# A change to a kernel

A Trainium2 kernel in Tile. Each change is traced through the code before it is run; then its result is given, and at the end why.

## The inputs

From the reference program:

~~~python
D_MODEL = 1024
BATCH = 1
SEQ = 2048
DEPTH = 1
DEC_BATCH = 8
DEC_SEQ = 16
PAST_LEN = 1024
CHUNK = 64
D_MIX = D_MODEL
D_POOL = D_MIX // 4
D_GMLP = (D_MIX - D_POOL) // 2
D_CONV = D_MIX - D_POOL - D_GMLP
POOL_WINDOWS = (2, 4, 8, 16)
N_POOL_GROUPS = len(POOL_WINDOWS)
POOL_GROUP = D_POOL // N_POOL_GROUPS
POOL_CTX = max(POOL_WINDOWS) - 1
GMLP_CHUNK = 128
GMLP_HEADS = 4
GMLP_HEAD_DIM = D_GMLP // GMLP_HEADS
CONV_WIDTH = 31
CONV_CTX = CONV_WIDTH - 1
COL_SIZES = (D_POOL, D_POOL, D_GMLP, D_GMLP, D_GMLP, D_CONV, D_CONV, D_CONV)
D_IN = sum(COL_SIZES)
SPLITS = tuple(int(s) for s in np.cumsum(COL_SIZES)[:-1])
ALPHA = (2 * DEPTH) ** 0.25
BETA = (8 * DEPTH) ** -0.25
LN_EPS = 1e-5
kernel_name = 'hybrid_pool_gmlp_conformer_stream_step'
_first_inputs = setup_inputs
_narrow_inputs = setup_inputs
~~~

The reference program's inputs, by name, type and shape:

~~~text
x_prompt: float32 [1, 2048, 1024]
x_sample: float32 [8, 16, 1024]
state_pool: float32 [1, 8, 15, 256]
state_conv: float32 [1, 8, 30, 384]
w_in: float32 [1, 1024, 2816]
pool_w: float32 [1, 4, 64, 64]
pool_scale: float32 [1, 256]
gmlp_ln_g: float32 [1, 384]
gmlp_ln_b: float32 [1, 384]
gmlp_w: float32 [1, 4, 128, 128]
gmlp_b: float32 [1, 4, 128]
conv_w: float32 [1, 31, 384]
conv_b: float32 [1, 384]
conv_ln_g: float32 [1, 384]
conv_ln_b: float32 [1, 384]
conv_pw_w: float32 [1, 384, 384]
conv_pw_b: float32 [1, 384]
w_out: float32 [1, 1024, 1024]
b_out: float32 [1, 1024]
ln_g: float32 [1, 1024]
ln_b: float32 [1, 1024]
~~~

## The kernel

This version passes the check below.

~~~python
import heapq
from contextlib import ExitStack
import concourse.bass as bass
import concourse.tile as tile
from concourse import mybir
from concourse._compat import with_exitstack
from concourse.masks import make_identity
F32 = mybir.dt.float32
F32R = mybir.dt.float32r
AF = mybir.ActivationFunctionType
ALU = mybir.AluOpType
D = 1024
P = 128
KT = D // P
SEQ = 2048
NB, TS = 8, 16
NTILE = SEQ // P + 1
POOLC, CONVC = 15, 30
TAPS = 31
ALPHA = 2.0 ** 0.25
EPS = 1e-5
COL = {"a": 0, "ga": 256, "u": 512, "v": 896, "gb": 1280, "c1": 1664, "c2": 2048, "gc": 2432}
GROUPS = [
    [("c2", 0), ("c1", 0), ("c2", 1)],
    [("c1", 1), ("c2", 2), ("c1", 2)],
    [("ga", 0), ("a", 0)],
    [("ga", 1), ("a", 1)],
    [("v", 0), ("v", 1), ("v", 2)],
    [("gb", 0), ("gb", 1), ("gb", 2)],
    [("u", 0), ("u", 1), ("u", 2)],
    [("gc", 0), ("gc", 1), ("gc", 2)],
]
BLOCKS = [list(range(0, 6)), list(range(6, 12)), list(range(12, 17))]
TMAX = 768
TAILQ = 9
RING, STAGE = 6, 4
START = 6.0
WARM = 8
STEP = 3.9
CST = {}
_n = 0
for _name, _w in [("cb", 3), ("clg", 3), ("clb", 3), ("pwb", 3), ("psc", 2), ("bs", 4), ("bss", 4),
                  ("invw", 2), ("mask", 2), ("cnt", 32), ("cw", 3 * TAPS)]:
    CST[_name] = (_n, _n + _w)
    _n += _w
NCST = _n
def splits(total):
    tiles = total // P
    n = -(-tiles // 3)
    out, t = [], 0
    for i in range(n):
        w = -(-(tiles - t) // (n - i))
        out.append((t * P, w * P))
        t += w
    return out
@with_exitstack
def encoder_kernel(ctx: ExitStack, tc: tile.TileContext, a):
    nc = tc.nc
    PS = bass.MemoryType.PSUM
    const = ctx.enter_context(tc.tile_pool(name="const", bufs=1))
    core = ctx.enter_context(tc.tile_pool(name="core", bufs=1))
    psm = ctx.enter_context(tc.tile_pool(name="psm", bufs=6, space=PS))
    pst = ctx.enter_context(tc.tile_pool(name="pst", bufs=2, space=PS))
    dram = ctx.enter_context(tc.tile_pool(name="dram", bufs=1, space=bass.MemoryType.DRAM))
    ctx.enter_context(tc.manual_schedule())
    class Clock:
        pe = START
        dve = 0.0
        seq = 0
    events, fill = [], []
    def after(us, fn):
        Clock.seq += 1
        heapq.heappush(events, (Clock.pe + us, Clock.seq, fn))
    def run_fill():
        while fill and Clock.dve < Clock.pe - 0:
            fill.pop(0)[1]()
    def drain(tag=None):
        while fill and (tag is None or any(t == tag for t, _ in fill)):
            fill.pop(0)[1]()
    def poll(us):
        Clock.pe += us
        while events and events[0][0] <= Clock.pe:
            heapq.heappop(events)[2]()
        run_fill()
    def flush():
        while events:
            heapq.heappop(events)[2]()
    class Vector:
        def __getattr__(self, name):
            fn = getattr(nc.vector, name)
            def call(*args, **kw):
                size = kw["in_"] if name.startswith("bn") else kw["out"] if "out" in kw else args[0]
                n = 1
                for d in size.shape[1:]:
                    n *= d
                over = 0.13 if name == "scalar_tensor_tensor" else 0.07
                Clock.dve += over + 1.05 * n / (1920 if name == "tensor_scalar" else 960)
                return fn(*args, **kw)
            return call
    vec = Vector()
    warm = const.tile([P, 1], F32, name="warm")
    nc.vector.memset(warm, 0.0)
    nc.scalar.activation(out=warm, in_=warm, func=AF.Silu)
    mhalf = const.tile([P, 1], F32, name="mhalf")
    nc.gpsimd.memset(mhalf, -0.5)
    ring = {}
    def split(hi, lo, src, then=None):
        nc.scalar.copy(hi, src)
        def low():
            vec.tensor_tensor(out=lo, in0=src, in1=hi.bitcast(F32), op=ALU.subtract)
            if then is not None:
                then()
        if ring.get("ready"):
            after(1.0, low)
        else:
            low()
    def stage():
        return core.tile([P, TMAX], F32, tag="stage", bufs=STAGE, name="stage")
    class Piece:
        def __init__(self, key, src, cols):
            self.key, self.n, self.cols = key, src.shape[1], cols
            self.st = stage()[:, :self.n * cols].rearrange("p (k c) -> p k c", k=self.n)
            nc.sync.dma_start(out=self.st, in_=src)
        def split(self, then=None):
            hi = core.tile([P, 2, 384], F32R, tag="whi", bufs=RING, name="whi")
            lo = core.tile([P, 2, 384], F32R, tag="wlo", bufs=RING, name="wlo")
            split(hi[:, :self.n, :self.cols], lo[:, :self.n, :self.cols], self.st, then)
            ring.setdefault(self.key, []).append((hi, lo))
    def wslice(key, k, c0, n):
        hi, lo = ring[key][k // 2]
        return hi[:, k % 2, c0:c0 + n], lo[:, k % 2, c0:c0 + n]
    def mm3(outs, kdim=KT, hook=None):
        for k in range(kdim):
            for ps, lhs, rhs in outs:
                lh, ll = lhs(k)
                rh, rl = rhs(k)
                nc.tensor.matmul(ps, lh, rh, start=(k == 0), stop=False)
                nc.tensor.matmul(ps, lh, rl, start=False, stop=False)
                nc.tensor.matmul(ps, ll, rh, start=False, stop=(k == kdim - 1))
            if hook is not None:
                hook(k)
            poll(sum(3 * (o[0].shape[-1] / 2400 + 0.0025) for o in outs))
        Clock.dve = max(Clock.dve, Clock.pe)
    gofs = []
    o = 0
    for g in GROUPS:
        gofs.append(o)
        o += len(g) * P * KT
    def w_in(key, g):
        w = len(GROUPS[g]) * P
        v = a["w_in"][:, gofs[g]:gofs[g] + KT * w].rearrange("p (k c) -> p k c", k=KT)
        return [lambda k0=k0: Piece(key, v[:, k0:k0 + 2, :], w) for k0 in range(0, KT, 2)]
    xhi = [None] * (KT // 2)
    xlo = [None] * (KT // 2)
    class XRow:
        def __init__(self, b, k, mid=None):
            self.k, self.T = k, len(BLOCKS[b]) * P
            t0 = BLOCKS[b][0] * P
            self.st = stage()[:, :self.T]
            src = a["xT"][k * P:(k + 1) * P, t0:t0 + self.T]
            if mid is None:
                nc.sync.dma_start(out=self.st, in_=src)
            else:
                nc.sync.dma_start(out=self.st[:, :384], in_=src[:, :384])
                mid()
                nc.sync.dma_start(out=self.st[:, 384:], in_=src[:, 384:])
        def split(self, then=None, halves=False):
            kp, h = divmod(self.k, 2)
            if h == 0:
                xhi[kp] = core.tile([P, 2, TMAX], F32R, tag=f"xhi{kp}", name=f"xhi{kp}")
                xlo[kp] = core.tile([P, 2, TMAX], F32R, tag=f"xlo{kp}", name=f"xlo{kp}")
            for t in (slice(0, 384), slice(384, self.T)) if halves else (slice(0, self.T),):
                split(xhi[kp][:, h, t], xlo[kp][:, h, t], self.st[:, t], then)
    def xslice(k, t0, n):
        return xhi[k // 2][:, k % 2, t0:t0 + n], xlo[k // 2][:, k % 2, t0:t0 + n]
    wz = const.tile([P, 512], mybir.dt.bfloat16, name="wz")
    nc.gpsimd.memset(wz, 0.0)
    wps = pst.tile([P, 512], F32, tag="tr", name="wps")
    for _ in range(WARM):
        nc.tensor.matmul(wps, wz[:, 0:P], wz, start=True, stop=True)
    wg = w_in((0, 0), 0)
    wv = a["w_in"][:, 0:KT * 384].rearrange("p (k c) -> p k c", k=KT)
    w0 = stage().rearrange("p (k c) -> p k c", k=2)
    whi0 = core.tile([P, 2, 384], F32R, tag="whi", bufs=RING, name="whi")
    wlo0 = core.tile([P, 2, 384], F32R, tag="wlo", bufs=RING, name="wlo")
    ring[0, 0] = [(whi0, wlo0)]
    rows = []
    for k in range(2):
        rows.append(XRow(0, k, lambda k=k: nc.sync.dma_start(out=w0[:, k, :], in_=wv[:, k, :])))
    w1 = wg[1]()
    for k in range(2):
        nc.vector.tensor_copy(whi0[:, k, :], w0[:, k, :])
        nc.vector.tensor_tensor(out=wlo0[:, k, :], in0=w0[:, k, :], in1=whi0[:, k, :].bitcast(F32),
                                op=ALU.subtract)
        rows[k].split(halves=True)
    w1.split()
    for k in range(2, KT, 2):
        rows = [XRow(0, k), XRow(0, k + 1)]
        if k < 6:
            w1 = wg[k // 2 + 1]()
        for r in rows:
            r.split()
        if k < 6:
            w1.split()
    cst = const.tile([P, NCST], F32, name="cst")
    nc.sync.dma_start(out=cst, in_=a["cst"])
    def C(name, j=0, n=1):
        return cst[:, CST[name][0] + j:CST[name][0] + j + n]
    ident = const.tile([P, P], F32, name="ident")
    make_identity(nc, ident)
    cw = const.tile([P, 3 * TAPS], F32, name="cw")
    nc.vector.tensor_scalar_mul(cw, C("cw", 0, 3 * TAPS), 0.5)
    cp = ctx.enter_context(tc.tile_pool(name="convp", bufs=1))
    tmp_cm = tc.tile_pool(name="tmp", bufs=1, reuse_waits="tile")
    tmp = tmp_cm.__enter__()
    vg = tmp.tile([P, 384], F32, name="vg")
    vb = tmp.tile([P, 384], F32, name="vb")
    wst = tmp.tile([P, 4, P], F32, name="wst_c")
    wss = tmp.tile([P, 4, P], F32, name="wss_c")
    pw = tmp.tile([P, 2, P], F32, name="poolw")
    nc.gpsimd.memset(wss, 0.0)
    nc.gpsimd.memset(pw, 0.0)
    def load_v():
        nc.sync.dma_start(out=vg, in_=a["gmlp_ln_g"].partition_broadcast(P))
        nc.sync.dma_start(out=vb, in_=a["gmlp_ln_b"].partition_broadcast(P))
        nc.sync.dma_start(out=wst, in_=a["gw"])
    def load_pool():
        for j in range(2):
            for h in range(2):
                r = slice(h * 64, h * 64 + 64)
                nc.sync.dma_start(out=pw[r, j, r], in_=a["pool_w"][2 * j + h])
    def load_small():
        for i in range(NB):
            r = slice(i * TS, (i + 1) * TS)
            nc.sync.dma_start(out=wss[r, :, r], in_=a["gw"][0:TS, :, 0:TS])
    def keep_lower(w):
        nc.gpsimd.affine_select(out=w, in_=w, compare_op=ALU.is_ge, fill=0.0, base=0,
                                pattern=[[0, 4], [1, P]], channel_multiplier=-1)
    after(12, load_pool)
    after(32, load_v)
    after(45, lambda: keep_lower(wst))
    after(130, load_small)
    after(145, lambda: keep_lower(wss))
    mixd = [dram.tile([P, D], F32, name=f"mix{i}") for i in range(NTILE)]
    halo_a = const.tile([P, 2, POOLC], F32, name="halo_a")
    halo_c = const.tile([P, 3, CONVC], F32, name="halo_c")
    nc.gpsimd.memset(halo_a, 0.0)
    nc.gpsimd.memset(halo_c, 0.0)
    exts = cp.tile([P, 3, NB, CONVC + TS], F32, name="cexts")
    aexts = tmp.tile([P, 2, NB, POOLC + TS], F32, name="aexts")
    def load_states():
        for j in range(3):
            nc.sync.dma_start(out=exts[:, j, :, 0:CONVC], in_=a["state_conv"][j * P:(j + 1) * P])
        for j in range(2):
            nc.sync.dma_start(out=aexts[:, j, :, 0:POOLC], in_=a["state_pool"][j * P:(j + 1) * P])
    def double_states():
        nc.gpsimd.tensor_scalar(exts[:, :, :, 0:CONVC], exts[:, :, :, 0:CONVC], 2.0, 0.0,
                                op0=ALU.mult, op1=ALU.add)
    after(240, load_states)
    after(255, double_states)
    def stats(src, npiece, nm, then):
        st = const.tile([P, npiece, 6], F32, tag=f"st{npiece}", bufs=4, name=nm + "st")
        for i in range(npiece):
            vec.bn_stats(out=st[:, i, :], in_=src(i))
        mv = const.tile([P, 2], F32, tag="mv", bufs=4, name=nm + "mv")
        vec.bn_aggr(out=mv, in_=st.rearrange("p a b -> p (a b)"))
        def rest():
            r = rstd(mv, nm)
            after(1.2, lambda: then(*r))
        after(1.0, rest)
    def rstd(mv, nm):
        rs = const.tile([P, 1], F32, tag="rs", bufs=4, name=nm + "rs")
        nc.gpsimd.tensor_scalar(rs, mv[:, 1:2], 1.0, EPS, op0=ALU.mult, op1=ALU.add)
        nc.gpsimd.tensor_tensor(out=rs, in0=rs, in1=mhalf, op=ALU.pow)
        nm_ = const.tile([P, 1], F32, tag="nm", bufs=4, name=nm + "nm")
        nc.gpsimd.tensor_scalar(nm_, mv[:, 0:1], rs, -1.0, op0=ALU.mult, op1=ALU.mult)
        return rs, nm_
    def normalise(out, src, rs, nm_):
        nc.scalar.activation(out=out, in_=src, func=AF.Identity, scale=rs, bias=nm_)
    pwhi = const.tile([P, 3, 384], F32R, name="pwhi")
    pwlo = const.tile([P, 3, 384], F32R, name="pwlo")
    def load_pw():
        st = [stage()[:, :384] for _ in range(3)]
        for k in range(3):
            nc.sync.dma_start(out=st[k], in_=a["conv_pw_w"][k * P:(k + 1) * P, :])
        for k in range(3):
            split(pwhi[:, k, :], pwlo[:, k, :], st[k])
    conv_state = {}
    def prompt_width(b):
        return min(len(BLOCKS[b]), SEQ // P - BLOCKS[b][0]) * P
    def c_in(b, todo, wkey, hook=None):
        T, Tp = len(BLOCKS[b]) * P, prompt_width(b)
        runs, pss = [], {}
        for what, j, c0 in todo:
            if what == "c2":
                drain(j)
                ext = cp.tile([P, CONVC + TMAX], F32, tag=f"cext{j}", name=f"cext{j}")
                conv_state[(b, "ext", j)] = ext
                nc.gpsimd.tensor_copy(ext[:, 0:CONVC], halo_c[:, j, :])
            for t0, n in splits(T):
                ps = psm.tile([P, 512], F32, tag="mm", name="ps_c")
                pss[(what, j, t0)] = ps
                runs.append((ps[:, :n], lambda k, c0=c0: wslice(wkey, k, c0, P),
                             lambda k, t0=t0, n=n: xslice(k, t0, n)))
        if len(todo) > 1:
            mm3(runs)
        for what, j, c0 in todo:
            ext = conv_state[(b, "ext", j)]
            for t0, n in splits(T):
                if len(todo) == 1:
                    mm3([runs.pop(0)], hook=hook if t0 > 0 else None)
                ps = pss[(what, j, t0)]
                m = max(min(n, Tp - t0), 0)
                pieces = []
                if m > 0:
                    pieces.append((ext[:, CONVC + t0:CONVC + t0 + m], ps[:, :m]))
                if m < n:
                    pieces.append((exts[:, j, :, CONVC:], ps[:, m:n].rearrange("p (b t) -> p b t", b=NB)))
                for e, p in pieces:
                    if what == "c2":
                        nc.scalar.activation(out=e, in_=p, func=AF.Tanh, scale=0.5)
                    else:
                        vec.scalar_tensor_tensor(out=e, in0=e, scalar=1.0, in1=p,
                                                       op0=ALU.add, op1=ALU.mult)
            if what == "c1":
                nc.gpsimd.tensor_copy(halo_c[:, j, :], ext[:, Tp:Tp + CONVC])
                if conv_state.get("held") is None:
                    conv(b, j)
                else:
                    conv_state["held"].append(lambda j=j: conv(b, j))
    def conv(b, j):
        T, Tp = len(BLOCKS[b]) * P, prompt_width(b)
        ext = conv_state[(b, "ext", j)]
        acc = cp.tile([P, TMAX], F32, tag=f"acc{j}", name=f"acc{j}")
        conv_state[(b, "acc", j)] = acc
        parts = [(acc[:, 0:Tp], lambda k: ext[:, k:k + Tp])]
        if T > Tp:
            parts.append((acc[:, Tp:T].rearrange("p (b t) -> p b t", b=NB),
                          lambda k: exts[:, j, :, k:k + TS]))
        def tap(k, out, src):
            w = cw[:, j * TAPS + k:j * TAPS + k + 1]
            if k == 0:
                vec.tensor_scalar(out, src(k), w, C("cb", j), op0=ALU.mult, op1=ALU.add)
            else:
                vec.scalar_tensor_tensor(out=out, in0=src(k), scalar=w, in1=out, op0=ALU.mult, op1=ALU.add)
        for k in range(TAPS):
            for out, src in parts:
                fill.append((j, lambda k=k, out=out, src=src: tap(k, out, src)))
        if T > Tp:
            def states():
                ns = cp.tile([P, 384], F32, tag="s", name="ncs")[:, :(1 + NB) * CONVC]
                ns = ns.rearrange("p (i t) -> p i t", t=CONVC)
                nc.scalar.mul(ns[:, 0, :], ext[:, Tp:Tp + CONVC], 0.5)
                nc.scalar.mul(ns[:, 1:, :], exts[:, j, :, TS:TS + CONVC], 0.5)
                nc.sync.dma_start(out=a["o_conv_p"][j * P:(j + 1) * P], in_=ns[:, 0, :])
                nc.sync.dma_start(out=a["o_conv_s"][j * P:(j + 1) * P], in_=ns[:, 1:, :])
            after(4, states)
    def c_gate(b, todo, wkey, hook=None):
        T = len(BLOCKS[b]) * P
        runs = []
        for j, c0 in todo:
            if j == 0:
                conv_state[(b, "sg")] = cp.tile([P, 3, TMAX], F32, tag="sgc", name="sgc")
            for t0, n in splits(T):
                ps = psm.tile([P, 512], F32, tag="mm", name="ps_gc")
                runs.append((ps[:, :n], lambda k, c0=c0: wslice(wkey, k, c0, P),
                             lambda k, t0=t0, n=n: xslice(k, t0, n)))
        if len(todo) > 1:
            mm3(runs, hook=hook)
        sg = conv_state[(b, "sg")]
        for j, c0 in todo:
            for t0, n in splits(T):
                r = runs.pop(0)
                if len(todo) == 1:
                    mm3([r], hook=hook if t0 > 0 else None)
                nc.scalar.activation(out=sg[:, j, t0:t0 + n], in_=r[0], func=AF.Silu)
    def tail_steps(b):
        st = {}
        def there(t0, i):
            tp = pst.tile([P, 384], F32, tag="tr", name="tp_c")
            for j in range(3):
                nc.tensor.transpose(tp[:, j * P:(j + 1) * P],
                                    conv_state[(b, "acc", j)][:, t0 + i * P:t0 + (i + 1) * P], ident)
            z = cp.tile([P, 384], F32, tag="zc", bufs=6, name="zc")
            after(0.4, lambda: stats(lambda _: tp, 1, "c", lambda rs, nm_: normalise(z, tp, rs, nm_)))
            st["z", t0, i] = z
        def back(t0, n, j):
            tb = pst.tile([P, 384], F32, tag="tr", name="tb_c")
            for i in range(n // P):
                nc.tensor.transpose(tb[:, i * P:(i + 1) * P], st["z", t0, i][:, j * P:(j + 1) * P], ident)
            s = cp.tile([P, 384], F32, tag="s", name="s")
            hi = cp.tile([P, 384], F32R, tag=f"shi{j}", name="shi")
            lo = cp.tile([P, 384], F32R, tag=f"slo{j}", name="slo")
            def gate():
                nc.scalar.activation(out=s[:, :n], in_=tb[:, :n], func=AF.Silu,
                                     scale=C("clg", j), bias=C("clb", j))
                split(hi[:, :n], lo[:, :n], s[:, :n])
            after(0.4, gate)
            st["s", t0, j] = (hi, lo)
        def pointwise(t0, n, j):
            nt = n // P
            if j == 0:
                st["m", t0] = cp.tile([P, 3, 3, P], F32, tag="mixs", bufs=1, name="mixs")
            m = st["m", t0]
            sg = conv_state[(b, "sg")]
            ps = psm.tile([P, 512], F32, tag="mm", name="ps_pw")
            mm3([(ps[:, :n], lambda k: (pwhi[:, k, j * P:(j + 1) * P], pwlo[:, k, j * P:(j + 1) * P]),
                  lambda k: (st["s", t0, k][0][:, :n], st["s", t0, k][1][:, :n]))], 3)
            vec.scalar_tensor_tensor(
                out=m[:, :nt, j, :], scalar=C("pwb", j), op0=ALU.add, op1=ALU.mult,
                in0=ps[:, :n].rearrange("p (i t) -> p i t", t=P),
                in1=sg[:, j, t0:t0 + n].rearrange("p (i t) -> p i t", t=P))
            if j == 2:
                for i in range(nt):
                    after(2, lambda i=i: nc.sync.dma_start(out=mixd[BLOCKS[b][t0 // P + i]][:, 5 * P:8 * P],
                                                           in_=m[:, i].rearrange("p j t -> p (j t)")))
        todo = splits(len(BLOCKS[b]) * P)
        for t0, n in todo:
            for i in range(n // P):
                yield lambda: there(t0, i)
        held, conv_state["held"] = conv_state["held"], None
        for fn in held:
            fn()
        for t0, n in todo:
            yield None
            for j in range(3):
                yield lambda: back(t0, n, j)
            yield None
            for j in range(3):
                yield lambda: pointwise(t0, n, j)
    def spread(steps):
        def go():
            try:
                fn = next(steps)
            except StopIteration:
                return
            if fn is not None:
                fn()
            after(STEP, go)
        go()
    b_state = {}
    def b_v(b, wkey, hook=None):
        tiles = BLOCKS[b]
        zb = tmp.tile([P, TMAX // P, 384], F32, tag="wide", name="zb")
        b_state[b] = zb
        i = 0
        while i < len(tiles):
            run = [q for q in tiles[i:i + 3] if q < NTILE - 1] or [tiles[i]]
            sample = run[0] == NTILE - 1
            vn = tmp.tile([P, 3, 384], F32, tag="vn", bufs=2, name="vn")
            for r, q in enumerate(run):
                ps = psm.tile([P, 512], F32, tag="mm", name="ps_v")
                t0 = (i + r) * P
                mm3([(ps[:, :384], lambda k: xslice(k, t0, P), lambda k: wslice(wkey, k, 0, 384))],
                    hook=hook if i + r == len(tiles) - 1 else None)
                def norm(rs, nm_, o=vn[:, r, :], ps=ps):
                    normalise(o, ps[:, :384], rs, nm_)
                    def gain():
                        nc.gpsimd.tensor_tensor(out=o, in0=o, in1=vg, op=ALU.mult)
                        nc.gpsimd.tensor_tensor(out=o, in0=o, in1=vb, op=ALU.add)
                    after(0.8, gain)
                stats(lambda _: ps[:, :384], 1, "v", norm)
            if sample:
                after(7, lambda vn=vn: nc.sync.dma_start(out=a["o_v"], in_=vn[:, 0, :]))
            def mix(hs, i=i, n=len(run), vn=vn, sample=sample):
                for h in hs:
                    ps = psm.tile([P, 512], F32, tag="mm", name="ps_z")
                    pv = ps[:, :n * 96].rearrange("p (r c) -> p r c", c=96)
                    nc.tensor.matmul(pv, (wss if sample else wst)[:, h, :], vn[:, :n, h * 96:(h + 1) * 96],
                                     start=True, stop=True)
                    nc.scalar.activation(out=zb[:, i:i + n, h * 96:(h + 1) * 96], in_=pv, func=AF.Identity,
                                         bias=C("bss" if sample else "bs", h), scale=1.0)
            after(10, lambda mix=mix: mix((0, 1)))
            after(11.5, lambda mix=mix: mix((2, 3)))
            i += len(run)
    def b_gate(b, wkey, hook=None):
        zb = b_state[b]
        for i in range(len(BLOCKS[b])):
            ps = psm.tile([P, 512], F32, tag="mm", name="ps_gb")
            mm3([(ps[:, :384], lambda k: xslice(k, i * P, P), lambda k: wslice(wkey, k, 0, 384))],
                hook=hook if i == len(BLOCKS[b]) - 1 else None)
            sg = tmp.tile([P, 384], F32, tag="sg", bufs=4, name="sgb")
            nc.scalar.activation(out=sg, in_=ps[:, :384], func=AF.Silu)
            after(11, lambda i=i, sg=sg: nc.gpsimd.tensor_tensor(out=zb[:, i, :], in0=zb[:, i, :], in1=sg,
                                                                op=ALU.mult))
    def b_u(b, wkey, hook=None):
        zb = b_state[b]
        for i, q in enumerate(BLOCKS[b]):
            ps = psm.tile([P, 512], F32, tag="mm", name="ps_u")
            mm3([(ps[:, :384], lambda k: xslice(k, i * P, P), lambda k: wslice(wkey, k, 0, 384))],
                hook=hook if i == len(BLOCKS[b]) - 1 else None)
            def out(ps=ps, i=i, q=q):
                yb = tmp.tile([P, 384], F32, tag="yb", bufs=2, name="yb")
                vec.tensor_tensor(out=yb, in0=ps[:, :384], in1=zb[:, i, :], op=ALU.mult)
                def turn():
                    tp = pst.tile([P, 384], F32, tag="tr", name="tp_b")
                    for j in range(3):
                        nc.tensor.transpose(tp[:, j * P:(j + 1) * P], yb[:, j * P:(j + 1) * P], ident)
                    st = tmp.tile([P, 384], F32, tag="yt", bufs=2, name="yt")
                    after(0.4, lambda: nc.scalar.copy(st, tp))
                    after(2.4, lambda: nc.sync.dma_start(out=mixd[q][:, 2 * P:5 * P], in_=st))
                after(3, turn)
            if i < 3:
                after(4, out)
            else:
                out()
    a_state = {}
    def a_gate(b, j, wkey, c0, hook=None):
        T = len(BLOCKS[b]) * P
        sg = tmp.tile([P, TMAX], F32, tag="sga", bufs=2, name="sga")
        a_state[j] = sg
        for t0, n in splits(T):
            ps = psm.tile([P, 512], F32, tag="mm", name="ps_ga")
            mm3([(ps[:, :n], lambda k: wslice(wkey, k, c0, P), lambda k: xslice(k, t0, n))],
                hook=hook if t0 > 0 else None)
            nc.scalar.activation(out=sg[:, t0:t0 + n], in_=ps[:, :n], func=AF.Silu)
    def a_main(b, j, wkey, c0, hook=None):
        T, Tp = len(BLOCKS[b]) * P, prompt_width(b)
        ext = tmp.tile([P, 1152], F32, tag="vn", bufs=2, name="aext")[:, :POOLC + TMAX]
        nc.gpsimd.tensor_copy(ext[:, 0:POOLC], halo_a[:, j, :])
        for t0, n in splits(T):
            ps = psm.tile([P, 512], F32, tag="mm", name="ps_a")
            mm3([(ps[:, :n], lambda k: wslice(wkey, k, c0, P), lambda k: xslice(k, t0, n))],
                hook=hook if t0 > 0 else None)
            m = max(min(n, Tp - t0), 0)
            if m > 0:
                nc.scalar.copy(ext[:, POOLC + t0:POOLC + t0 + m], ps[:, :m])
            if m < n:
                nc.scalar.copy(aexts[:, j, :, POOLC:], ps[:, m:n].rearrange("p (b t) -> p b t", b=NB))
        nc.gpsimd.tensor_copy(halo_a[:, j, :], ext[:, Tp:Tp + POOLC])
        d = tmp.tile([P, 1152], F32, tag="vn", bufs=2, name="dpool")
        def windows(x, s1, s2, out, L, first):
            cur, w, bufs_ = x, 1, [s1, s2]
            for step in range(1 if j == 0 else 3):
                lo = 2 * w - 1
                dst = bufs_[step % 2]
                vec.tensor_tensor(out=dst(lo, L), in0=cur(lo, L), in1=cur(lo - w, L - w), op=ALU.add)
                cur, w = dst, 2 * w
            dst = s2 if cur is s1 else s1
            vec.scalar_tensor_tensor(out=dst(POOLC, L), in0=cur(POOLC - w, L - w), scalar=C("mask", j),
                                           in1=cur(POOLC, L), op0=ALU.mult, op1=ALU.add)
            if first:
                vec.tensor_tensor(out=dst(POOLC, POOLC + 16), in0=dst(POOLC, POOLC + 16),
                                        in1=C("cnt", 16 * j, 16), op=ALU.mult)
            vec.scalar_tensor_tensor(out=out, in0=dst(POOLC, L), scalar=C("invw", j), in1=x(POOLC, L),
                                           op0=ALU.mult, op1=ALU.subtract)
        wide = tmp.tile([P, TMAX // P, 384], F32, tag="wide", name="s12").rearrange("p a b -> p (a b)")
        s1, s2 = wide[:, 0:POOLC + TMAX], wide[:, POOLC + TMAX:2 * (POOLC + TMAX)]
        windows(lambda p, q: ext[:, p:q], lambda p, q: s1[:, p:q], lambda p, q: s2[:, p:q],
                d[:, 0:Tp], POOLC + Tp, b == 0)
        if T > Tp:
            r1 = tmp.tile([P, NB, POOLC + TS], F32, tag="r1", name="r1")
            r2 = tmp.tile([P, NB, POOLC + TS], F32, tag="r2", name="r2")
            windows(lambda p, q: aexts[:, j, :, p:q], lambda p, q: r1[:, :, p:q], lambda p, q: r2[:, :, p:q],
                    d[:, Tp:T].rearrange("p (b t) -> p b t", b=NB), POOLC + TS, False)
            def states():
                nc.sync.dma_start(out=a["o_pool_p"][j * P:(j + 1) * P], in_=ext[:, Tp:Tp + POOLC])
                nc.sync.dma_start(out=a["o_pool_s"][j * P:(j + 1) * P], in_=aexts[:, j, :, TS:TS + POOLC])
            after(4, states)
        sg = a_state[j]
        def mix(t0, n):
            ps = psm.tile([P, 512], F32, tag="mm", name="ps_pool")
            nc.tensor.matmul(ps[:, :n], pw[:, j, :], d[:, t0:t0 + n], start=True, stop=True)
            st = tmp.tile([P, 384], F32, tag="ya", bufs=2, name="ya")
            vec.scalar_tensor_tensor(out=st[:, :n], in0=ps[:, :n], scalar=C("psc", j),
                                           in1=sg[:, t0:t0 + n], op0=ALU.mult, op1=ALU.mult)
            for i in range(n // P):
                after(2, lambda i=i: nc.sync.dma_start(out=mixd[BLOCKS[b][t0 // P + i]][:, j * P:(j + 1) * P],
                                                       in_=st[:, i * P:(i + 1) * P]))
        for i, (t0, n) in enumerate(splits(T)):
            after(9 + 2 * i, lambda t0=t0, n=n: mix(t0, n))
    class Loader:
        def __init__(self, jobs):
            self.jobs, self.out, self.used = list(jobs), [], 0
            self.start()
        def start(self):
            while self.jobs and self.used + self.jobs[0][1] <= STAGE:
                fn, w = self.jobs.pop(0)
                self.used += w
                self.out.append((fn(), w))
        def next(self, n=1):
            for _ in range(n):
                if self.out:
                    job, w = self.out.pop(0)
                    job.split(lambda w=w: self.free(w))
        def free(self, w):
            self.used -= w
            self.start()
        def hook(self, plan):
            return lambda k: self.next(plan.get(k, 0))
    LASTB, LASTG = len(BLOCKS) - 1, len(GROUPS) - 1
    def group_work(b, g, hook):
        key, group = (b, g), GROUPS[g]
        what = group[0][0]
        if what in ("v", "gb", "u"):
            {"v": b_v, "gb": b_gate, "u": b_u}[what](b, key, hook)
        elif what in ("c1", "c2"):
            todo = [(w, j, c * P) for c, (w, j) in enumerate(group)]
            if g == 0:
                c_in(b, todo[:2], key)
                todo = todo[2:]
            for i, t in enumerate(todo):
                c_in(b, [t], key, hook if i == len(todo) - 1 else None)
        elif g == LASTG:
            c_gate(b, [(0, 0)], key)
            c_gate(b, [(1, P), (2, 2 * P)], key, hook)
        else:
            for c, (what, j) in enumerate(group):
                {"ga": a_gate, "a": a_main}[what](b, j, key, c * P, hook if c == len(group) - 1 else None)
    ring["ready"] = True
    after(60, load_pw)
    for b in range(len(BLOCKS)):
        if b > 0:
            drain()
            conv_state["held"] = []
            spread(tail_steps(b - 1))
        for g in range(LASTG):
            loads = Loader([(fn, 1) for fn in w_in((b, g + 1), g + 1)])
            after(6, loads.next)
            after(9, loads.next)
            group_work(b, g, loads.hook({1: 1, 3: 1}))
        if b < LASTB:
            W = [(fn, 1) for fn in w_in((b + 1, 0), 0)]
            X = [(lambda k=k: XRow(b + 1, k), 1) for k in range(KT)]
            loads = Loader(W[:2] + X[:1] + W[2:3] + X[1:3] + W[3:] + X[3:])
            group_work(b, LASTG, loads.hook({1: 1, 2: 1, 3: 2, 4: 2, 5: 2, 6: 2, 7: 1}))
            loads.next(2)
            X = None
    flush()
    tmp_cm.__exit__(None, None, None)
    op = ctx.enter_context(tc.tile_pool(name="outp", bufs=1, reuse_waits="tile"))
    ahead = {}
    class Mixed:
        def __init__(self, q):
            self.q = q
            self.st = [(c0, n, stage()[:, :n]) for c0, n in ((0, TMAX), (TMAX, D - TMAX))]
            for c0, n, st in self.st:
                nc.sync.dma_start(out=st, in_=mixd[q][:, c0:c0 + n])
        def split(self, then=None):
            mhi = op.tile([P, KT, P], F32R, tag="mhi", bufs=3, name="mhi")
            mlo = op.tile([P, KT, P], F32R, tag="mlo", bufs=3, name="mlo")
            for c0, n, st in self.st:
                split(mhi.rearrange("p k t -> p (k t)")[:, c0:c0 + n],
                      mlo.rearrange("p k t -> p (k t)")[:, c0:c0 + n], st, then if c0 > 0 else None)
            ahead[self.q] = (mhi, mlo)
    wv = a["w_out"].rearrange("(k p) c -> p k c", p=P)
    wo = []
    class WRow:
        def __init__(self, k):
            self.k, self.st = k, stage()
            nc.sync.dma_start(out=self.st, in_=wv[:, k, 0:TMAX])
        def split(self, then=None):
            kp, h = divmod(self.k, 2)
            if h == 0:
                wo.append((core.tile([P, 2, TMAX], F32R, tag=f"xhi{kp}", name=f"wohi{kp}"),
                           core.tile([P, 2, TMAX], F32R, tag=f"xlo{kp}", name=f"wolo{kp}")))
            split(wo[kp][0][:, h, :], wo[kp][1][:, h, :], self.st, then)
    jobs = [(lambda q=q: Mixed(q), 2) for q in range(3)]
    for kp in range(KT // 2):
        jobs += [(lambda k=k: WRow(k), 1) for k in (2 * kp, 2 * kp + 1)]
        jobs.append((lambda kp=kp: Piece("wo", wv[:, 2 * kp:2 * kp + 2, TMAX:D], D - TMAX), 1))
    loads = Loader(jobs)
    group_work(LASTB, LASTG, loads.hook({1: 2, 2: 1, 3: 2, 4: 1, 5: 2, 6: 1}))
    while loads.out:
        loads.next()
        flush()
    bc = {}
    for nm in ("b_out", "ln_g", "ln_b"):
        bc[nm] = op.tile([P, D], F32, name=nm)
        nc.sync.dma_start(out=bc[nm], in_=a[nm].partition_broadcast(P))
    nc.gpsimd.tensor_scalar(bc["b_out"], bc["b_out"], 1.0 / ALPHA, 0.0, op0=ALU.mult, op1=ALU.add)
    def wout(k, c0, n):
        if c0 >= TMAX:
            return wslice("wo", k, c0 - TMAX, n)
        hi, lo = wo[k // 2]
        return hi[:, k % 2, c0:c0 + n], lo[:, k % 2, c0:c0 + n]
    NS = ((0, 384), (384, 384), (768, 256))
    resid = {}
    last = const.tile([P, KT, 6], F32, name="last")
    def load_resid(q):
        xr = op.tile([P, D], F32, tag="xr", bufs=4, name="xr")
        nc.sync.dma_start(out=xr, in_=a["x_prompt"][q * P:(q + 1) * P, :] if q < NTILE - 1 else a["x_sample"])
        resid[q] = xr
    def add_bias(q):
        nc.gpsimd.tensor_tensor(out=resid[q], in0=resid[q], in1=bc["b_out"], op=ALU.add)
    def out_runs(q):
        mhi, mlo = ahead.pop(q)
        runs = []
        for c0, n in NS:
            ps = psm.tile([P, 512], F32, tag="mm", name="ps_o")
            runs.append((ps[:, :n], lambda k: (mhi[:, k, :], mlo[:, k, :]), lambda k, c0=c0, n=n: wout(k, c0, n)))
        return runs
    def out_finish(q, runs, together):
        y = resid[q]
        for (c0, n), r in zip(NS, runs):
            if not together:
                mm3([r])
            vec.scalar_tensor_tensor(out=y[:, c0:c0 + n], in0=y[:, c0:c0 + n], scalar=ALPHA,
                                     in1=r[0], op0=ALU.mult, op1=ALU.add)
            if q == NTILE - 1:
                for i in range(c0 // P, (c0 + n) // P):
                    vec.bn_stats(out=last[:, i, :], in_=y[:, i * P:(i + 1) * P])
        dst = a["o_y"][q * P:(q + 1) * P, :] if q < NTILE - 1 else a["o_ys"]
        if q < NTILE - 1:
            def norm(rs, nm_):
                normalise(y, y, rs, nm_)
                after(1.2, gain)
            def gain():
                vec.tensor_tensor(out=y, in0=y, in1=bc["ln_g"], op=ALU.mult)
                vec.tensor_tensor(out=y, in0=y, in1=bc["ln_b"], op=ALU.add)
                after(2.5, lambda: nc.sync.dma_start(out=dst, in_=y))
            after(0.2, lambda: stats(lambda i: y[:, i * 512:(i + 1) * 512], 2, "o", norm))
        else:
            mv = const.tile([P, 2], F32, name="lmv")
            vec.bn_aggr(out=mv, in_=last.rearrange("p a b -> p (a b)"))
            rs, nm_ = rstd(mv, "l")
            c2 = slice(896, D)
            normalise(y[:, c2], y[:, c2], rs, nm_)
            nc.gpsimd.tensor_tensor(out=y[:, c2], in0=y[:, c2], in1=bc["ln_g"][:, c2], op=ALU.mult)
            nc.gpsimd.tensor_tensor(out=y[:, c2], in0=y[:, c2], in1=bc["ln_b"][:, c2], op=ALU.add)
            halves = (slice(0, 448), slice(448, 896))
            for c in halves:
                vec.scalar_tensor_tensor(out=y[:, c], in0=y[:, c], scalar=mv[:, 0:1], in1=bc["ln_g"][:, c],
                                         op0=ALU.subtract, op1=ALU.mult)
            for c in halves:
                vec.scalar_tensor_tensor(out=y[:, c], in0=y[:, c], scalar=rs, in1=bc["ln_b"][:, c],
                                         op0=ALU.mult, op1=ALU.add)
                nc.sync.dma_start(out=dst[:, c], in_=y[:, c])
            nc.sync.dma_start(out=dst[:, c2], in_=y[:, c2])
    for q in range(4):
        load_resid(q)
    for q in range(3):
        add_bias(q)
    both = [out_runs(q) for q in range(2)]
    mm3([r for t in both for r in t])
    for q in range(2):
        out_finish(q, both[q], True)
    tail = tail_steps(LASTB)
    nxt = Mixed(3)
    for q in range(2, NTILE):
        if tail is not None and (not fill or q == TAILQ):
            drain()
            conv_state["held"] = []
            after(2.5, lambda tail=tail: spread(tail))
            tail = None
        if q + 1 < NTILE:
            after(3, nxt.split)
            nxt = Mixed(q + 2) if q + 2 < NTILE else None
            after(3, lambda q=q: add_bias(q + 1))
        if 4 <= q + 2 < NTILE:
            after(9.5 if q == 2 else 1, lambda q=q: load_resid(q + 2))
        out_finish(q, out_runs(q), False)
    flush()
_OUTS = {
    "o_y": (SEQ, D), "o_ys": (P, D), "o_pool_p": (256, POOLC), "o_conv_p": (384, CONVC),
    "o_pool_s": (256, NB, POOLC), "o_conv_s": (384, NB, CONVC), "o_v": (P, 384),
}
def kernel(**inputs):
    import numpy as np
    import concourse.bacc as bacc
    from concourse.bass_utils import run_bass_kernel_spmd
    x = {k: np.asarray(v) for k, v in inputs.items()}
    f32 = np.float32
    xs = x["x_sample"].reshape(P, D)
    win = x["w_in"][0]
    parts = []
    for g in GROUPS:
        cols = np.concatenate([win[:, COL[n] + j * P:COL[n] + (j + 1) * P] for n, j in g], axis=1)
        parts.append(cols.reshape(KT, P, -1).transpose(1, 0, 2).reshape(P, -1))
    cst = np.zeros((P, NCST), f32)
    def put(name, arr):
        cst[:, CST[name][0]:CST[name][1]] = arr
    for name, key, n in (("cb", "conv_b", 3), ("clg", "conv_ln_g", 3), ("clb", "conv_ln_b", 3),
                         ("pwb", "conv_pw_b", 3), ("psc", "pool_scale", 2)):
        put(name, x[key][0].reshape(n, P).T)
    put("bs", x["gmlp_b"][0].T)
    put("bss", np.concatenate([x["gmlp_b"][0][:, :TS].T] * NB, axis=0))
    put("cw", x["conv_w"][0].T.reshape(3, P, TAPS).transpose(1, 0, 2).reshape(P, 3 * TAPS))
    win_of = [[2, 4], [8, 16]]
    for j in range(2):
        for h in range(2):
            r, w = slice(64 * h, 64 * h + 64), win_of[j][h]
            cst[r, CST["invw"][0] + j] = 1.0 / w
            cst[r, CST["mask"][0] + j] = float(h)
            for t in range(16):
                cst[r, CST["cnt"][0] + 16 * j + t] = w / min(w, t + 1)
    arrays = {
        "xT": np.concatenate([x["x_prompt"][0].T, xs.T], axis=1),
        "x_prompt": x["x_prompt"][0], "x_sample": xs,
        "w_in": np.concatenate(parts, axis=1), "w_out": x["w_out"][0],
        "cst": cst, "gw": x["gmlp_w"][0].transpose(2, 0, 1), "pool_w": x["pool_w"][0],
        "conv_pw_w": x["conv_pw_w"][0],
        "state_pool": x["state_pool"][0].transpose(2, 0, 1),
        "state_conv": x["state_conv"][0].transpose(2, 0, 1),
        "gmlp_ln_g": x["gmlp_ln_g"][0], "gmlp_ln_b": x["gmlp_ln_b"][0],
        "b_out": x["b_out"][0], "ln_g": x["ln_g"][0], "ln_b": x["ln_b"][0],
    }
    arrays = {f"in_{k}": np.ascontiguousarray(v) for k, v in arrays.items()}
    nc = bacc.Bacc("TRN2", target_bir_lowering=False, num_devices=1, dynamic_dma_scratch_size=1024)
    aps = {}
    for k, v in arrays.items():
        aps[k[3:]] = nc.dram_tensor(k, v.shape, mybir.dt.from_np(v.dtype), kind="ExternalInput").ap()
    for k, s in _OUTS.items():
        aps[k] = nc.dram_tensor(k, s, F32, kind="ExternalOutput").ap()
    with tile.TileContext(nc) as tc:
        encoder_kernel(tc, aps)
    got = run_bass_kernel_spmd(nc, [arrays], core_ids=[0]).results[0]
    return (
        got["o_y"].reshape(1, SEQ, D),
        got["o_ys"].reshape(NB, TS, D),
        np.ascontiguousarray(got["o_pool_p"].T).reshape(1, 1, POOLC, 256),
        np.ascontiguousarray(got["o_conv_p"].T).reshape(1, 1, CONVC, 384),
        np.ascontiguousarray(got["o_pool_s"].transpose(1, 2, 0))[None],
        np.ascontiguousarray(got["o_conv_s"].transpose(1, 2, 0))[None],
        got["o_v"].reshape(1, NB, TS, 384),
    )
~~~

## The check

Each version is built for the chip and then run in the instruction-level simulator with its race detector on. The run must end, and the outputs must be finite and agree with the reference within bounds. A version can fail by a data race, a semaphore race, a deadlock, NaN or inf, wrong values, a read of memory that it has not written, or a refusal by the build. The simulator fills memory that was never written with NaN and refuses most reads of bytes that still belong to an earlier tile. Tile gives a tile its slot at its first write; tiles of one tag take their slots in the order in which the code first writes them, while other ready work may be reordered; a deadlock over slots is found when the kernel is built.

## Change 1, to the kernel above

~~~diff
--- before.py
+++ after.py
@@ -72,7 +72,7 @@
         Clock.seq += 1
         heapq.heappush(events, (Clock.pe + us, Clock.seq, fn))
     def run_fill():
-        while fill and Clock.dve < Clock.pe - 0:
+        while fill and Clock.dve < Clock.pe - 0.5:
             fill.pop(0)[1]()
     def drain(tag=None):
         while fill and (tag is None or any(t == tag for t, _ in fill)):
~~~

### Trace

1. The diff has one hunk. `run_fill` now pops a queued convolution tap only while `Clock.dve < Clock.pe - 0.5`; the bound was `- 0`. `Clock` is a build-time estimate, so the hunk moves the trace position of the VectorE tap instructions. These read `ext`/`exts` and write `acc` (tags `cext{j}`, `acc{j}`). No shape, pool, bank or operand changes.

2. How far do taps move? One 384-column `mm3` polls eight times by 3*(384/2400+0.0025) = 0.4875 us. A 768-column tap costs 0.13+0.84 = 0.97.
Old bound, starting level: pops at k-steps 1, 2, 4, 6 and 8, so five taps, with dve ahead by 0.95.
New bound: pops at 2 (0.475>0), 4 (1.45>0.97), 6 (2.425>1.94) and 8 (3.4>2.91), so four.
The closing `Clock.dve = max(Clock.dve, Clock.pe)` can now discard up to 0.5 us per `mm3`. Taps are late by one tap plus these discards.

3. Do PE-side events move? `after` stamps `Clock.pe + us`, and `poll` fires on `Clock.pe`. Neither reads `Clock.dve`. Loads, evacuations and tail steps therefore keep their places, except where code tests `fill`.

4. Can a late tap read a replaced `ext`? For blocks 1 and 2, `drain()` precedes `spread(tail_steps(b - 1))` and the first group, and `c_in` also calls `drain(j)` before the new `cext{j}` is written. Every old tap is traced before the halo copy. The line `drain(j)` closes this.

5. Can `acc{j}` be read before its taps, or a new one be written before the old one's readers? Transposes start only after `drain()`. New convolutions go into `held` and are released once the generator passes its last `there`: six in block 1's tail, at about 6*4.1 = 25 us. That release does not depend on dve. Both directions hold, so neither a NaN read nor a slot cycle arises on `acc`.

6. Are the taps themselves in order? `fill.pop(0)` keeps k = 0..30 FIFO, and Tile orders the read-after-write on `acc`. `exts` gets its sample columns in block 2 only, before `conv(2, j)`. `states` reads `ext` and `exts`, never `acc`.

7. The remaining test is `not fill or q == TAILQ`. Could the last tail start too late? Block 2 has five tiles in splits of 3 and 2. Steps are 0-4 `there`, 5 None, 6-8 `back`, 9 None, 10-12 `pointwise`, and the last pointwise is step 20. With about 4.1 us per step plus the nested `mm3`, tiles 12-14 are stored near 58 us after the start and tiles 15-16 near 96 us. One q takes 8*(2*0.4875+0.3275) = 10.4 us. `Mixed(12)` is traced at q=10 and `Mixed(15)` at q=13. The start q must satisfy (10-s)*10.4+4.4 >= 58 and (13-s)*10.4+8.8 >= 96, so s must be at most 4. A start at 9 would read unwritten `mixd[12]`. The margin must be counted.

8. When does fill empty? Block 2 PE time: 13 feature slabs of 6.52 (85), 15 token products of 3.9 (58), 6 nested pointwise (9), giving 152 us, of which 127 follow the release at 25. Taps: 93*(0.69+0.27) = 89 us. Other VectorE work after release: weight splits 20, final-group splits 11, pooling 10, v and u 5, gates 2, tail 6, about 54. The total of 143 against 127 leaves about 16. The six-run `mm3` for q=0,1 gives 20.8 us more, so the old code empties with about 5 us spare and starts at q=2.

9. New loss: some 35 `mm3` calls each discard 0 to 0.5 us, about 0.12 on average, so about 4 us plus one tap. Fill is then empty at q=2 or has a few taps left. Each output q has about 4 us spare beside its splits, statistics and gain, so s=3 is the likely worst. At s=3, q=10 begins at 73+4.4 = 77 against 58, and q=13 at 104+8.8 = 113 against 96. Only extreme discards near 15 us would push s to 5.

10. Would s=3 upset slots? `zc` has six buffers for five tiles, and `tr` and `mm` tiles are consumed by short events of fixed delay. A shift by one q keeps their order of use.

11. Forecast: every forced drain keeps ordering. The riskiest access is the `Mixed(12)` read of `mixd[12]`, held by `not fill` turning true by q=4. The estimate gives 2 or 3, so a pass is expected, with residual risk of an unwritten DRAM read.

Verdict before the run: it passes the check (chance of passing: 85 in 100).

### Result

The version produced NaN or inf.

~~~text
NonfiniteError: mix12_194 has 16384 nan elements, 16.666666666666664%
~~~

## Trying a fix

Step 7 found this fault: `mix12` is the DRAM tile read by `Mixed(12)`, and 16384 NaN elements, 16.67% of 128 x 768, are its unwritten convolution columns 640 to 767. The `- 0.5` bound left taps queued past q=4; `TAILQ = 9` forces the tail too late.

~~~diff
--- before.py
+++ after.py
@@ -33,5 +33,5 @@
 BLOCKS = [list(range(0, 6)), list(range(6, 12)), list(range(12, 17))]
 TMAX = 768
-TAILQ = 9
+TAILQ = 3
 RING, STAGE = 6, 4
 START = 6.0
~~~

At q=3 the leftover taps are drained and the tail starts. Even with 4.4 us per step, tiles 12 to 14 are stored near 62 us and 15 to 16 near 100 us; `Mixed(12)` comes near 77 us and `Mixed(15)` near 111 us. The drain changes only trace order on VectorE, and taps still precede the transposes. Slot demand in `tr`, `mm` and `xr` stays periodic, so a new deadlock is a small risk. Chance of passing: 93 in 100.

The patched version passed the check.

The run confirms that a tail start at q=3 passes with the `- 0.5` bound kept; it was not run on a chip. The patch cures the fault: the stores are traced before the `Mixed` reads. It gives up the spreading of any taps still queued at q=3, which `drain()` now traces together. The two versions differ only in `TAILQ`, so an empty `fill` at q=2 or q=3 would have made the failing version start its tail as the patched one does. As one failed and the other passed, taps were still queued at q=3 and the forced drain fired there. The words "past q=4" above go further than the runs show: the failing start came at q=4 or later, and a start at q=4 was not tried.

## Why change 1 failed

A DRAM read traced before its write has no producer to wait for. The rule follows from trace order in the code. Before the change only `not fill`, turning true early enough, protected the read; `TAILQ = 9` never could. The later bound, and the lag that `Clock.dve = max(Clock.dve, Clock.pe)` discards, removed that protection. A chip would be harmed: it would load whatever DRAM held and put it into the output product.

The trace in hindsight. Steps 8 and 9 went wrong. Step 8 took "about 5 us spare" as the difference of two rounded sums near 140 us. Step 9 charged "about 0.12 on average" to 35 `mm3` calls, though up to 0.5 each allows about 17 us, and the two runs together show that "2 or 3", which step 11 repeats, was false: the tail of the failing version started at q=4 or later. It also gave each output q about 4 us of spare while ignoring discards in its own three calls. Running the clock through `poll`, `run_fill` and `max` call by call would have given the start.

Smaller slips: the final-group splits come to about 13.6 us, not 11. Steps 7 and 9 charge 8.8 us to the last tail's six nested products, but its second split has 256 columns, so they total about 7.3 us; the bound on the start stays at q=4. In step 2 the fourth tap pops at k-step 7 (2.9125>2.91), not 8; the count of four holds. Step 3's claim that events keep their places needed its own exception, the start of the last tail, carried to the verdict.

Steps 4 to 6 are not contradicted. Step 10 argued its slot claim only for a shift of one q, which is the most that the patched version allows from a start at q=2; its pass agrees with that claim.

To carry over. When a build-time clock decides when a producer is traced, simulate that clock until the condition fires and compare with the first read. If the fallback, here `TAILQ`, is already too late, an averaged margin is no proof.
